# A change to a kernel

A Trainium2 kernel in Tile. Each change is traced through the code before it is run; then its result is given, and at the end why.

## The inputs

From the reference program:

~~~python
D_MODEL = 2048
BATCH = 1
SEQ = 256
DEPTH = 1
NSA_HEADS = 8
NSA_KV_GROUPS = 2
NSA_HEAD_DIM = 128
CMP_LEN = 32
CMP_STRIDE = 16
SLC_BLOCK = 64
SLC_TOPK = 8
WINDOW = 512
WIN_QBLOCK = 128
SLC_QBLOCK = 64
SSD_INNER = D_MODEL
SSD_HEAD_DIM = 64
SSD_HEADS = SSD_INNER // SSD_HEAD_DIM
SSD_GROUPS = 4
SSD_STATE = 128
SSD_CONV = 4
SSD_CHUNK = 128
RET_HEADS = 4
RET_QK_DIM = 128
RET_V_DIM = 256
RET_CHUNK = 128
D_FF = -(-8 * D_MODEL // (3 * 256)) * 256
NSA_Q = NSA_HEADS * NSA_HEAD_DIM
NSA_KV = NSA_KV_GROUPS * NSA_HEAD_DIM
SSD_BC = SSD_GROUPS * SSD_STATE
SSD_CONV_DIM = SSD_INNER + 2 * SSD_BC
RET_QK = RET_HEADS * RET_QK_DIM
RET_V = RET_HEADS * RET_V_DIM
IN_SPLITS = (NSA_Q, 6 * NSA_KV, 3 * NSA_HEADS, SSD_INNER, SSD_CONV_DIM, SSD_HEADS, 2 * RET_QK, RET_V, RET_V, 3 * D_MODEL)
D_IN = sum(IN_SPLITS)
NEG_INF = -1e30
FORCE_SCORE = 1e9
EPS = 1e-6
kernel_name = 'hybrid_nsa_ssd_retention_block'
_first_inputs = setup_inputs
_narrow_inputs = setup_inputs
~~~

The reference program's inputs, by name, type and shape:

~~~text
x: float32 [1, 256, 2048]
norm_mix: float32 [1, 2048]
w_in: float32 [1, 2048, 16952]
cmp_k_pe: float32 [1, 32, 128]
cmp_k_w1: float32 [1, 4096, 128]
cmp_k_w2: float32 [1, 128, 128]
cmp_v_pe: float32 [1, 32, 128]
cmp_v_w1: float32 [1, 4096, 128]
cmp_v_w2: float32 [1, 128, 128]
conv_w: float32 [1, 4, 3072]
conv_b: float32 [1, 3072]
dt_bias: float32 [1, 32]
a_log: float32 [1, 32]
d_skip: float32 [1, 32]
ssd_norm: float32 [1, 2048]
ret_norm: float32 [1, 4, 256]
p_nsa: float32 [1, 1024, 2048]
p_ssd: float32 [1, 2048, 2048]
p_ret: float32 [1, 1024, 2048]
w_out: float32 [1, 2048, 2048]
norm_ffn: float32 [1, 2048]
w_gate: float32 [1, 2048, 5632]
w_up: float32 [1, 2048, 5632]
w_down: float32 [1, 5632, 2048]
norm_final: float32 [2048]
~~~

## The kernel

This version passes the check below. Parts that the changes do not touch are left out, as marked.

~~~python
import math
from collections import deque
from contextlib import ExitStack
import numpy as np
import concourse.bass as bass
import concourse.tile as tile
from concourse import mybir
F32 = mybir.dt.float32
F32R = mybir.dt.float32r
AF = mybir.ActivationFunctionType
OP = mybir.AluOpType
AX = mybir.AxisListType
PSUM = bass.MemoryType.PSUM
DRAM = bass.MemoryType.DRAM
P = 128
D = 2048
S = 256
NT = 2
KD = D // P
D_FF = 5632
KF = D_FF // P
EPS = 1e-6
NEG = -1e32
O_Q, O_KV, O_Z, O_X, O_B, O_C = 0, 1024, 2584, 4632, 6680, 7192
O_RQ, O_RV, O_RG, O_MG = 7736, 8760, 9784, 10808
NSA_SLOPES = [2.0 ** -(i + 1) for i in range(8)]
NCMP = 15
NC2 = 32
CMP_LEN, CMP_STRIDE = 32, 16
def _constants():
# ... lines 31 to 38 left out
    diff = (i[:, None] - i[None, :]).astype(np.float64)
# ... lines 40 to 57 left out
    for names in ([n for n in parts if n not in late + nsa], late, nsa):
# ... lines 59 to 62 left out
        packed.append(np.ascontiguousarray(np.concatenate([parts[n] for n in names], axis=1)))
    return (*packed, off)
_CST, _CSTR, _CSTN, _COFF = _constants()
_POFF = {}
def _params(i):
    def cols(a, n):
        return np.asarray(a).reshape(n, P).T
    parts = {
        "nmix": cols(i["norm_mix"], 16),
# ... lines 72 to 77 left out
        "vpe": np.asarray(i["cmp_v_pe"])[0].T,
        "dtb": np.broadcast_to(np.asarray(i["dt_bias"]), (P, 32)),
        "alog": np.broadcast_to(np.asarray(i["a_log"]), (P, 32)),
        "dskip": np.broadcast_to(np.asarray(i["d_skip"]), (P, 32)),
    }
    o = 0
    for n, a in parts.items():
        _POFF[n] = (o, o + a.shape[1])
        o += a.shape[1]
    return np.ascontiguousarray(np.concatenate(list(parts.values()), axis=1))
def _build(tc, a):
    nc = tc.nc
    ctx = ExitStack()
    w_in = a["w_in"]
    def pool(name, bufs=1, side=None, space=None, waits="tile"):
        kw = {}
        if space is not None:
            kw["space"] = space
        if side is not None:
            kw["side"] = side
        if space is not DRAM:
            kw["reuse_waits"] = waits
        es = ExitStack()
        p = es.enter_context(tc.tile_pool(name=name, bufs=bufs, **kw))
        return p, es
    cp, _c = pool("const", side="right")
    ctx.enter_context(_c)
    rawp, _c = pool("raw", 4, side="right")
    ctx.enter_context(_c)
    hlp, _c = pool("hl", 4)
    ctx.enter_context(_c)
    ap_, _c = pool("acts")
    ctx.enter_context(_c)
    mp, _c = pool("main", 4, space=PSUM)
    ctx.enter_context(_c)
    xp, _c = pool("aux", 4, space=PSUM)
    ctx.enter_context(_c)
    dp, _c = pool("bounce", 1, space=DRAM)
    ctx.enter_context(_c)
    def act(out, in_, func, **kw):
        nc.scalar.activation(out, in_, func, **kw)
    V = nc.vector
    def aux(name="ax"):
        return xp.tile([P, 512], F32, tag="ax", name=name)
    cst = cp.tile([P, _CST.shape[1]], F32, name="cst")
    prm = cp.tile([P, a["prm"].shape[1]], F32, name="prm")
    with tc.high_priority(offset=100000):
        nc.scalar.dma_start(prm, a["prm"])
    def C(n, of=None):
        lo, hi = _COFF[n]
        return (cst if of is None else of)[:, lo:hi]
    def R(n):
        lo, hi = _POFF[n]
        return prm[:, lo:hi]
    ident = C("ident")
    tri = C("tri")
    mhalf = cp.tile([P, 8], F32, name="mhalf")
    nc.gpsimd.memset(mhalf, -0.5)
    hconv = cp.tile([P, 120], F32, name="hconv")
    def transpose(out, in_):
        n = in_.shape[0]
        nc.tensor.transpose(out, in_, ident[:n, :n])
    def rsqrt(out, in_, scale, eps):
        n = out.shape[1]
        nc.gpsimd.tensor_scalar(out, in_, scale, eps, OP.mult, OP.add)
        nc.gpsimd.tensor_tensor(out, out, mhalf[:, :n], OP.pow)
    urgent, steady, slow = deque(), deque(), deque()
    def pump():
        for q in (urgent, steady, slow):
            if q:
                try:
                    next(q[0])
                except StopIteration:
                    q.popleft()
                return
    def drain(*queues):
        for q in queues:
            while q:
                for _ in q.popleft():
                    pass
    def pause(n):
        for _ in range(n):
            yield
    def stream(xh, xl, K, w, c0, n, evac, tail=0, before=None, fine=False):
        ps = [mp.tile([P, 512], F32, tag="mp", name=f"mp{t}") for t in range(NT)]
        cnt = 0
        held = []
        for kq in range(0, K, 2):
            if before is not None:
                before(kq)
            parts = lambda kq: [slice(0, 1), slice(1, 2)] if fine and kq == 0 else [slice(0, 2)]
            raw = rawp.tile([P, 2, 512], F32, tag="raw", name="raw")
            src = w[kq * P:(kq + 2) * P, c0:c0 + n].rearrange("(k p) c -> p k c", p=P)
            wh = hlp.tile([P, 2, 512], F32R, tag="wh", name="wh")
            wl = hlp.tile([P, 2, 512], F32R, tag="wl", name="wl")
            with tc.high_priority(offset=3000):
                for ks in parts(kq):
                    nc.sync.dma_start(raw[:, ks, :n], src[:, ks, :])
                    act(wh[:, ks, :n], raw[:, ks, :n], AF.Copy)
                    V.tensor_tensor(wl[:, ks, :n], raw[:, ks, :n], wh[:, ks, :n], OP.subtract)
            if kq == K - 4:
                drain(urgent)
            held += [(kq + kk, kk, t, wh, wl) for kk in range(2) for t in range(NT)]
            if kq >= K - 2 * tail and kq < K - 2:
                continue
            if tail and kq == K - 2:
                held.sort(key=lambda e: (e[2], e[0]))
            for k, kk, t, h, l in held:
                ts = slice(t * P, (t + 1) * P)
                o = ps[t][:, :n]
                for i, (xx, ww) in enumerate(((xh, h), (xh, l), (xl, h))):
                    mm = nc.tensor.matmul(o, xx[:, k, ts], ww[:, kk, :n], start=(k == 0 and i == 0),
                                          stop=(k == K - 1 and i == 2))
                    if tail and k >= K - 2 * tail:
                        tc.keep_in_program_order(mm)
                    cnt += 1
                    if cnt % 3 == 0:
                        pump()
                if tail and k == K - 1 and t < NT - 1:
                    evac(t, ps[t][:, :n])
            held = []
        drain(urgent, steady)
        for t in range(NT - 1 if tail else 0, NT):
            evac(t, ps[t][:, :n])
    def to_features(src, c0, scale, s0, dh, dl, k0):
        for b in range(0, 4, 2):
            ps = aux("tf")
            for bb in range(2):
                for t in range(NT):
                    transpose(ps[:, bb * S + t * P: bb * S + (t + 1) * P],
                              src[:, t, c0 + (b + bb) * P: c0 + (b + bb + 1) * P])
                    yield
            for bb in range(2):
                k = k0 + b + bb
                pv = ps[:, bb * S:(bb + 1) * S]
                sv = scale[:, s0 + b + bb: s0 + b + bb + 1]
                act(dh[:, k, :], pv, AF.Copy, scale=sv)
                V.scalar_tensor_tensor(dl[:, k, :], pv, sv, dh[:, k, :], OP.mult, OP.subtract)
    def exchange(pl, src, queue, tag="tq", bufs=1):
        tq = pl.tile([P, 4, 8, 32], F32, tag=tag, name="tq", bufs=bufs)
        st = pl.tile([P, 4, 8, 32], F32, tag="xs", name="st_x", bufs=1)
        for t in range(NT):
            V.transpose(tq.rearrange("p b (f t) q -> p t f b q", t=NT)[:, t], src[:, t, :].rearrange("p (f b q) -> p f b q", f=4, b=4))
        for x in range(4):
            for b in range(4):
                queue.dma_start(st[32 * b:32 * b + 32, x], tq[32 * x:32 * x + 32, b])
        return st
    def quarters(d, k, n):
        return d[:, k:k + n, :].rearrange("p f (t a q) -> p a (f t) q", t=NT, a=4)
    def task_exchange(pl, src, dh, dl, k0, scale=None, gap=24, **kw):
        st = exchange(pl, src, nc.gpsimd, **kw)
        yield from pause(gap)
        oh, ol = quarters(dh, k0, 4), quarters(dl, k0, 4)
        if scale is not None:
            for f in range(4):
                v = st.rearrange("p a (f t) q -> p f a (t q)", f=4)[:, f]
                V.tensor_scalar(v, v, scale[:, f:f + 1], None, OP.mult)
        act(oh, st, AF.Copy)
        V.tensor_tensor(ol, st, oh, OP.subtract)
    uh = ap_.tile([P, KD, S], F32R, tag="ah", name="uh")
    ul = ap_.tile([P, KD, S], F32R, tag="al", name="ul")
    xt_pool, xt_es = pool("xt", side="right")
    xT = xt_pool.tile([P, KD, S], F32, name="xT")
    xsq = xt_pool.tile([P, 2, S], F32, name="xsq")
    xTr = a["xT"].rearrange("(k p) t -> p k t", p=P)
    ones = cp.tile([P, 1], F32, name="ones")
    nc.gpsimd.memset(ones, 1.0)
    idle = xt_pool.tile([P, 384], F32, name="idle")
    V.memset(idle, 0.0)
    warm = cp.tile([P, 1], F32, name="warm")
    def load_x(k, queue):
        queue.dma_start(xT[:, k, :], xTr[:, k, :])
    def use_x(k):
        sv = R("nmix")[:, k:k + 1]
        act(uh[:, k, :], xT[:, k, :], AF.Copy, scale=sv)
        V.scalar_tensor_tensor(ul[:, k, :], xT[:, k, :], sv, uh[:, k, :], OP.mult, OP.subtract)
    def square_x(k):
        if k < 2:
            act(xsq[:, k, :], xT[:, k, :], AF.Square)
        else:
            act(xT[:, k, :], xT[:, k, :], AF.Square)
            V.tensor_tensor(xsq[:, k % 2, :], xsq[:, k % 2, :], xT[:, k, :], OP.add)
    rstd = cp.tile([P, 2], F32, name="rstd")
    hrstd = cp.tile([P, 2], F32, name="hrstd")
    def row_norm(ps):
        for t in range(NT):
            for i in range(2):
                nc.tensor.matmul(ps[:, t:t + 1], xsq[:, i, t * P:(t + 1) * P], ones, start=(i == 0), stop=(i == 1))
        ssq = cp.tile([P, 2], F32, name="ssq")
        V.tensor_copy(ssq, ps[:, 0:2])
        rsqrt(rstd, ssq, 1.0 / D, EPS)
        V.tensor_scalar(hrstd, rstd, 0.5, None, OP.mult)
        V.tensor_scalar(hconv[:, 0:96], R("convw"), 0.5, None, OP.mult)
        V.tensor_scalar(hconv[:, 96:120], R("convb"), 0.5, None, OP.mult)
    def proj(c0, n, evac, **kw):
        stream(uh, ul, KD, w_in, c0, n, evac, **kw)
    nyp, ny_es = pool("nsay")
    cbst = [nyp.tile([P, CMP_LEN // 2, P], F32R, tag=f"yn{i}", name=f"cbst{i}") for i in range(2)]
    bp, b_es = pool("bigT")
    ysh = bp.tile([P, KD, S], F32R, tag="bh", name="ysh")
    ysl = bp.tile([P, KD, S], F32R, tag="bl", name="ysl")
    np1, np1_es = pool("nsa1")
    def evac_to(get, scale=None):
        box = []
        def f(t, ps):
            if not box:
                box.append(get())
            n = ps.shape[1]
            act(box[0][:, t, :n], ps, AF.Copy, scale=(rstd if scale is None else scale)[:, t:t + 1])
        f.box = box
        return f
    def conv_pair(src, c0, ch, dst):
        ps = aux("cv")
        for b in range(2):
            for t in range(NT):
                transpose(ps[:, b * S + t * P: b * S + (t + 1) * P],
                          src[:, t, c0 + b * P: c0 + (b + 1) * P])
                yield
        for b in range(2):
            c = ch + b
            pv = ps[:, b * S:(b + 1) * S]
            d = dst[:, b, :]
            act(d, pv, AF.Identity, scale=hconv[:, 72 + c:73 + c], bias=hconv[:, 96 + c:97 + c])
            for j in range(1, 4):
                wj = hconv[:, (3 - j) * 24 + c:(3 - j) * 24 + c + 1]
                V.scalar_tensor_tensor(d[:, j:], pv[:, :S - j], wj, d[:, j:], OP.mult, OP.add)
        th = sp_.tile([P, 2, S], F32, tag="th", name="th", bufs=2)
        act(th, dst, AF.Tanh)
        V.scalar_tensor_tensor(dst, th, 1.0, dst, OP.add, OP.mult)
    HN = 1056
    hpieces = ((0, 512), (512, 256), (768, 288))
    hps = [[(mp if c == 0 else xp).tile([P, 512], F32, tag="mp" if c == 0 else "ax", name="hp") for _ in range(NT)]
           for c in range(3)]
    with tc.high_priority(offset=90000):
        load_x(0, nc.sync)
        act(warm, ones, AF.Tanh)
        use_x(0)
        pre = hps[2][1]
        for i in range(4):
            nc.tensor.matmul(pre[:, 0:256], idle[:, 0:P], idle[:, P:384], start=True, stop=True)
    for k in range(KD):
        raw = xt_pool.tile([P, HN], F32, tag="hraw", name="hraw", bufs=5)
        wh = xt_pool.tile([P, HN], F32R, tag="hwh", name="hwh", bufs=3)
        wl = xt_pool.tile([P, HN], F32R, tag="hwl", name="hwl", bufs=3)
        with tc.high_priority(offset=3000):
            if k == 0:
                for c0, n in hpieces[:1] + ((512, 544),):
                    nc.sync.dma_start(raw[:, c0:c0 + n], w_in[0:P, O_B + c0:O_B + c0 + n])
                load_x(1, nc.sync)
            else:
                nc.sync.dma_start(raw, w_in[k * P:(k + 1) * P, O_B:O_B + HN])
                if k + 1 < KD:
                    load_x(k + 1, nc.sync)
            if k > 0:
                use_x(k)
            for c0, n in (hpieces[:1] + ((512, 544),) if k < 2 else ((0, HN),)):
                act(wh[:, c0:c0 + n], raw[:, c0:c0 + n], AF.Copy)
                V.tensor_tensor(wl[:, c0:c0 + n], raw[:, c0:c0 + n], wh[:, c0:c0 + n], OP.subtract)
        if k >= 2:
            square_x(k - 2)
        for c, (c0, n) in enumerate(hpieces):
            for t in range(NT):
                ts = slice(t * P, (t + 1) * P)
                for i, (xx, ww) in enumerate(((uh, wh), (uh, wl), (ul, wh))):
                    nc.tensor.matmul(hps[c][t][:, 0:n], xx[:, k, ts], ww[:, c0:c0 + n],
                                     start=(k == 0 and i == 0), stop=(k == KD - 1 and i == 2))
    nc.sync.dma_start(cst, a["cst"])
    for k in (KD - 2, KD - 1):
        square_x(k)
# ... lines 347 to 349 left out
    bt = sp_.tile([P, NT, 512], F32, tag="t4a", name="bt")
    ct = sp_.tile([P, NT, 544], F32, tag="t4b", name="ct")
# ... lines 352 to 354 left out
        c0, n = hpieces[c]
        for t in range(NT):
            act(ct[:, t, c0 - 512:c0 - 512 + n], hps[c][t][:, 0:n], AF.Copy, scale=rstd[:, t:t + 1])
    bc = sp_.tile([P, 8, S], F32, name="bc")
    btok = sp_.tile([P, 4, P], F32, name="btok")
    sm = sp_.tile([P, 10, 64], F32, name="sm")
    def task_b():
        yield from pause(4)
        for c in range(0, 4, 2):
            yield from conv_pair(bt, c * P, 16 + c, bc[:, c:c + 2, :])
        yield from pause(10)
        ps = aux("bk")
        for g in range(4):
            transpose(ps[:, g * P:(g + 1) * P], bc[:, g, 0:P])
            yield
        act(btok, ps.rearrange("p (g n) -> p g n", g=4), AF.Copy)
    steady.append(task_b())
    steady.append(conv_pair(ct, 0, 20, bc[:, 4:6, :]))
    def s64(i):
        return sm[:, i, :]
    def s3(i):
        return sm[:, i, :].rearrange("p (t h) -> p t h", t=NT)
# ... lines 377 to 379 left out
    adram = dp.tile([32, NT, P], F32, name="adram")
    def task_dt():
# ... lines 382 to 397 left out
        ps = aux("acum")
# ... lines 399 to 404 left out
        act_t = sp_.tile([32, NT, P], F32, name="act_t")
# ... lines 406 to 410 left out
    def h8(v):
        return v.rearrange("p (h q) -> p h q", h=8)
    def b64(v):
        return v.unsqueeze(2).broadcast_to([P, 8, 64])
    erows, ys, zs = {}, {}, {}
    def task_decay(g):
        hs = slice(8 * g, 8 * g + 8)
        erow = erows[g] = sp_.tile([P, 8, NT, P], F32, tag="e8", name="erow", bufs=2)
# ... lines 419 to 421 left out
        ps = aux("cb")
# ... lines 423 to 426 left out
        cbm = sp_.tile([P, NT, P], F32, tag="cbm", name="cbm")
# ... lines 428 to 446 left out
    def task_x(g, xg):
        hs = slice(8 * g, 8 * g + 8)
        erow = erows[g]
        xc = sp_.tile([P, 4, S], F32, tag="xc", name="xc")
# ... lines 451 to 453 left out
        xdt = sp_.tile([P, NT, 512], F32, tag="xdt", name="xdt")
        y = ys[g] = sp_.tile([P, NT, 512], F32, tag="y", name="y")
        xw = sp_.tile([P, 512], F32, tag="xw", name="xw")
# ... lines 457 to 466 left out
        ps = aux("st")
        nc.tensor.matmul(ps, btok[:, g, :], xw, start=True, stop=True)
        yield
        prev = sp_.tile([P, 512], F32, tag="prev", name="prev")
# ... lines 471 to 478 left out
        ps = aux("yo")
        nc.tensor.matmul(ps, bc[:, 4 + g, P:S], prev, start=True, stop=True)
        yield
        yo = sp_.tile([P, 512], F32, tag="prev", name="yo")
        V.tensor_tensor(h8(yo), h8(ps), b64(eac[:, hs]), OP.mult)
        V.tensor_tensor(y[:, 1, :], y[:, 1, :], yo, OP.add)
    def task_z(g, zg):
        y = ys[g]
        sq = sp_.tile([P, 4], F32, tag="sq", name="sq")
        for t in range(NT):
            th = sp_.tile([P, 512], F32, tag="th", name="thz", bufs=2)
# ... lines 490 to 497 left out
    for g in range(4):
        steady.append(task_decay(g))
        ev = evac_to(lambda: sp_.tile([P, NT, 512], F32, tag="t4a", name="xg"))
        proj(O_X + 512 * g, 512, ev)
        steady.append(task_x(g, ev.box[0]))
        ev = evac_to(lambda: sp_.tile([P, NT, 512], F32, tag="t4b", name="zg"), hrstd)
        proj(O_Z + 512 * g, 512, ev)
        steady.append(task_z(g, ev.box[0]))
    n4 = lambda nm: (lambda: np1.tile([P, NT, 512], F32, tag="n4", name=nm, bufs=2))
# ... lines 507 to 511 left out
    merged = mpool.tile([P, NT, D], F32, name="merged")
    gp, g_es = pool("mgate", side="right")
    np2, np2_es = pool("nsa2", side="right")
    NK = 2 * S + 16
    kTh = np2.tile([P, 2, NK], F32R, name="kTh")
    kTl = np2.tile([P, 2, NK], F32R, name="kTl")
    vth = np2.tile([P, NT, 2, S], F32R, name="vth")
    vtl = np2.tile([P, NT, 2, S], F32R, name="vtl")
    gates = np2.tile([P, NT, 24], F32, name="gates")
    blk = {}
    for b in range(2):
        blk[b] = np2.tile([P, CMP_LEN, NC2], F32, tag="bp", name=f"blk{b}", bufs=2)
    vch = np2.tile([P, 2, P], F32R, name="vch")
    vcl = np2.tile([P, 2, P], F32R, name="vcl")
    cstn = np2.tile([P, _CSTN.shape[1]], F32, name="cstn")
    nc.gpsimd.dma_start(cstn, a["cstn"])
    pcz = np2.tile([P, 4, P], F32, name="pcz")
    cscr = np2.tile([P, 2, NK], F32, tag="w1", name="cscr", bufs=2).rearrange("p a b -> p (a b)")
    hs, w2, uz = (cscr[:, i * S:(i + 1) * S].rearrange("p (b e) -> p b e", b=2) for i in range(3))
    u = cscr[:, 3 * S:4 * S].rearrange("p (i n) -> p i n", i=4)
    fold = cscr[:, 4 * S:4 * S + NC2]
    def split(dh, dl, src):
        act(dh, src, AF.Copy)
        V.tensor_tensor(dl, src, dh, OP.subtract)
    def mm3(out, lh, ll, rh, rl, start=True, stop=True):
        nc.tensor.matmul(out, lh, rh, start=start, stop=False)
        yield
        nc.tensor.matmul(out, lh, rl, start=False, stop=False)
        yield
        nc.tensor.matmul(out, ll, rh, start=False, stop=stop)
        yield
# ... lines 543 to 567 left out
    def task_compress():
# ... lines 569 to 571 left out
        ps = aux("c1")
        for q in range(8):
            raw = rawp.tile([P, 4, 2, P], F32, tag="raw", name="craw")
            wh = hlp.tile([P, 4, 2 * P], F32R, tag="wh", name="cwh")
            wl = hlp.tile([P, 4, 2 * P], F32R, tag="wl", name="cwl")
# ... lines 577 to 606 left out
        ps = aux("c2")
# ... lines 608 to 616 left out
        ps = aux("kt")
# ... lines 618 to 629 left out
    box = {}
    def evac_v(t, b, ps):
        act(vth[:, t, b, :], ps, AF.Copy, scale=rstd[:, t:t + 1])
        V.scalar_tensor_tensor(vtl[:, t, b, :], ps, rstd[:, t:t + 1], vth[:, t, b, :], OP.mult, OP.subtract)
    def evac_ks(t, ps):
        if t == 0:
            box["ks"] = n4("ks")()
        act(box["ks"][:, t, 0:S], ps[:, 0:S], AF.Copy, scale=rstd[:, t:t + 1])
        evac_v(t, 0, ps[:, S:2 * S])
# ... lines 639 to 644 left out
    def evac_vw(t, ps):
        evac_v(t, 1, ps[:, 0:S])
        act(gates[:, t, :], ps[:, S:S + 24], AF.Tanh, scale=hrstd[:, t:t + 1])
        V.tensor_scalar(gates[:, t, :], gates[:, t, :], 1.0, 0.5, OP.add, OP.mult)
    proj(O_KV + 1280, 280, evac_vw)
    qT = {}
    def task_q(g, q):
        qT[g] = [np2.tile([P, 4, S], F32R, tag=n, name=n) for n in ("qTh", "qTl")]
# ... lines 653 to 664 left out
    def task_attend(g, t):
        nk = (t + 1) * P
        qs = slice(t * P, (t + 1) * P)
        gt = gates[:, t, 12 * g:12 * g + 12].rearrange("p (j b) -> p j b", j=4)
        st = np2.tile([P, 4, 12], F32, tag="st", name="st", bufs=2)
# ... lines 670 to 673 left out
        for j in range(4):
            h = 4 * g + j
            if j % 2 == 0:
                pt = np2.tile([P, 2, NK], F32, tag="w1", name="pt", bufs=2)
# ... lines 678 to 684 left out
        def wide(i, j=None):
            v = pts[i]
            ap = [list(v.ap[0]), [NK, 2], [nk + 16, 2], [1, nk]]
            w = bass.AP(tensor=v.tensor, offset=v.offset, ap=ap)
            return w if j is None else w[:, j]
# ... lines 690 to 709 left out
        ps = aux("pcT")
# ... lines 711 to 713 left out
        pT = np2.tile([P, 2, 512], F32R, tag="bp", name="pcT", bufs=2)
        split(pT[:, 0, :], pT[:, 1, :], ps)
        todo = [(vch[:, g, :], vcl[:, g, :], pT[:, 0, :], pT[:, 1, :])]
        for b in range(2):
            for kb in range(t + 1):
# ... lines 719 to 723 left out
                pT = np2.tile([P, 2, 512], F32R, tag="bp", name="pT", bufs=2)
# ... lines 725 to 732 left out
    def nsa_queries(g):
        ev = evac_to(n4("q"))
        proj(O_Q + 512 * g, 512, ev)
        steady.append(task_q(g, ev.box[0]))
        for t in range(NT):
            slow.append(task_attend(g, t))
    ynh = nyp.tile([P, 8, S], F32R, tag="yn0", name="ynh")
    ynl = nyp.tile([P, 8, S], F32R, tag="yn1", name="ynl")
    nsa_queries(0)
    def merge(b, yh, yl, K, w, after=None, chunks=range(4)):
        for c in chunks:
            cs = slice(c * 512, (c + 1) * 512)
            box = []
            def ev_gate(t, ps):
                if not box:
                    box.append(gp.tile([P, NT, 512], F32, tag="gt", name="gt"))
                act(box[0][:, t, :], ps, AF.Tanh, scale=hrstd[:, t:t + 1])
            proj(O_MG + b * D + c * 512, 512, ev_gate)
            gt = box[0]
            def ev_p(t, ps):
                if b == 1:
                    V.scalar_tensor_tensor(merged[:, t, cs], gt[:, t, :], 1.0, ps, OP.add, OP.mult)
                else:
                    V.scalar_tensor_tensor(gt[:, t, :], gt[:, t, :], 1.0, ps, OP.add, OP.mult)
                    nc.gpsimd.tensor_tensor(merged[:, t, cs], merged[:, t, cs], gt[:, t, :], OP.add)
            stream(yh, yl, K, w, c * 512, 512, ev_p)
            if after is not None:
                after(c)
    merge(1, ysh, ysl, KD, a["p_ssd"], chunks=(0,))
    drain(slow)
    nsa_queries(1)
    merge(1, ysh, ysl, KD, a["p_ssd"], chunks=(1, 2, 3))
    drain(slow)
    np2_es.close()
    np1_es.close()
    b_es.close()
    ryp, ry_es = pool("rety")
    yrh = ryp.tile([P, 8, S], F32R, name="yrh")
    yrl = ryp.tile([P, 8, S], F32R, name="yrl")
    rp, r_es = pool("ret")
    cstr = rp.tile([P, _CSTR.shape[1]], F32, name="cstr")
    nc.gpsimd.dma_start(cstr, a["cstr"])
    rqT = rp.tile([P, 4, S], F32, name="rqT")
    rkT = rp.tile([P, 4, S], F32, name="rkT")
    qdT = rp.tile([P, 4, P], F32, name="qdT")
    kd = rp.tile([P, 4, P], F32, name="kd")
    rv = rp.tile([P, NT, 1024], F32, name="rv")
    rg = rp.tile([P, NT, 1024], F32, name="rg")
    yy = rp.tile([P, NT, 1024], F32, name="yy")
    rq = rp.tile([P, NT, 512], F32, tag="r4", name="rq", bufs=2)
    rk = rp.tile([P, NT, 512], F32, tag="r4", name="rk", bufs=2)
    def task_rt(src, dst):
        yield from pause(3)
        for hp in range(2):
# ... lines 787 to 792 left out
            pv = ps.rearrange("p (j l) -> p j l", j=2)
            act(dst[:, 2 * hp:2 * hp + 2, :], pv, AF.Copy)
            if src is rq:
                V.tensor_tensor(qdT[:, 2 * hp:2 * hp + 2, :], pv[:, :, P:S],
                                C("qdec", cstr).rearrange("p (h l) -> p h l", h=4)[:, 2 * hp:2 * hp + 2, :], OP.mult)
        if src is rk:
            V.tensor_tensor(kd, rk[:, 0, :].rearrange("p (h d) -> p h d", h=4),
                            C("kdec", cstr).unsqueeze(2).broadcast_to([P, 4, P]), OP.mult)
    def task_ret(heads):
        yield from pause(3)
        for h in heads:
            vs = slice(h * 256, (h + 1) * 256)
            ps = aux("rs")
            for t in range(NT):
                ts = slice(t * P, (t + 1) * P)
                nc.tensor.matmul(ps[:, ts], rkT[:, h, ts], rqT[:, h, ts], start=True, stop=True)
                yield
            sT = rp.tile([P, NT, P], F32, tag="sT", name="sT", bufs=2)
            V.tensor_tensor(sT, ps[:, 0:S].rearrange("p (t l) -> p t l", t=NT),
                            C("dmat", cstr)[:, h * P:(h + 1) * P].unsqueeze(1).broadcast_to([P, NT, P]), OP.mult)
            ps = aux("rp")
            nc.tensor.matmul(ps[:, 0:256], kd[:, h, :], rv[:, 0, vs], start=True, stop=True)
            yield
            rprev = rp.tile([P, 256], F32, tag="rprev", name="rprev", bufs=2)
            act(rprev, ps[:, 0:256], AF.Copy)
            yield from pause(4)
            ps = aux("ry")
            nc.tensor.matmul(ps[:, 0:256], sT[:, 0, :], rv[:, 0, vs], start=True, stop=True)
            yield
            nc.tensor.matmul(ps[:, 256:512], sT[:, 1, :], rv[:, 1, vs], start=True, stop=False)
            yield
            nc.tensor.matmul(ps[:, 256:512], qdT[:, h, :], rprev, start=False, stop=True)
            yield
            bn = rp.tile([P, NT, 10], F32, tag="bn", name="bn", bufs=2)
            for t in range(NT):
                V.bn_stats(bn[:, t, 0:6], ps[:, t * 256:(t + 1) * 256])
                V.bn_aggr(bn[:, t, 6:8], bn[:, t, 0:6])
                rsqrt(bn[:, t, 8:9], bn[:, t, 7:8], 1.0, EPS)
                V.tensor_scalar(yy[:, t, vs], ps[:, t * 256:(t + 1) * 256], bn[:, t, 6:7], bn[:, t, 8:9],
                                OP.subtract, OP.mult)
    def task_rg(c):
        cs = slice(c * 512, (c + 1) * 512)
        for t in range(NT):
            th = rp.tile([P, 512], F32, tag="rth", name="rth", bufs=2)
            act(th, rg[:, t, cs], AF.Tanh)
            V.scalar_tensor_tensor(rg[:, t, cs], th, 1.0, rg[:, t, cs], OP.add, OP.mult)
            V.tensor_tensor(yy[:, t, cs], yy[:, t, cs], rg[:, t, cs], OP.mult)
        yield from task_exchange(rp, yy[:, :, cs], yrh, yrl, 4 * c, R("retn")[:, 4 * c:4 * c + 4])
    proj(O_RQ, 512, evac_to(lambda: rq))
    steady.append(task_rt(rq, rqT))
    proj(O_RQ + 512, 512, evac_to(lambda: rk))
    steady.append(task_rt(rk, rkT))
    for c in range(2):
        proj(O_RV + 512 * c, 512, evac_to(lambda: rv[:, :, c * 512:(c + 1) * 512]))
        steady.append(task_ret((2 * c, 2 * c + 1)))
    for c in range(2):
        proj(O_RG + 512 * c, 512, evac_to(lambda: rg[:, :, c * 512:(c + 1) * 512], hrstd))
        steady.append(task_rg(c))
    merge(0, ynh, ynl, 8, a["p_nsa"])
    r_es.close()
    mtp, mt_es = pool("mT")
    mh = mtp.tile([P, KD, S], F32R, name="mh")
    ml = mtp.tile([P, KD, S], F32R, name="ml")
    def task_merged(c):
        if c < 3:
            yield from pause(2)
            yield from task_exchange(mtp, merged[:, :, c * 512:(c + 1) * 512], mh, ml, c * 4)
            return
        yield from pause(6)
        for t in range(NT):
# ... lines 863 to 866 left out
            pv = ps.rearrange("p (b q) -> p b q", b=4)
            o = (slice(None), slice(4 * c, 4 * c + 4), slice(t * P, (t + 1) * P))
            act(mh[o], pv, AF.Copy)
            V.tensor_tensor(ml[o], pv, mh[o], OP.subtract)
    merge(2, yrh, yrl, 8, a["p_ret"],
          after=lambda c: urgent.append(task_merged(c)))
    fh = ap_.tile([P, KD, S], F32R, tag="ah", name="fh")
    fl = ap_.tile([P, KD, S], F32R, tag="al", name="fl")
    sq2 = cp.tile([P, NT, 4], F32, name="sq2")
    r2 = cp.tile([P, 3, NT], F32, name="r2")
    xres = a["x"].rearrange("(t p) c -> p t c", p=P)
    box = {}
    def open_x2():
        g_es.close()
        m_es.close()
        x2p, box["x2es"] = pool("x2", side="right")
        box["x2"] = x2p.tile([P, NT, D], F32, name="x2")
        for c in range(4):
            nc.gpsimd.dma_start(box["x2"][:, :, c * 512:(c + 1) * 512], xres[:, :, c * 512:(c + 1) * 512])
        box["tmp"], box["tmpes"] = pool("ftmp", side="right")
    def task_f(c):
        if c < 3:
            yield from pause(2)
            yield from task_exchange(box["tmp"], box["x2"][:, :, c * 512:(c + 1) * 512], fh, fl, c * 4,
                                     R("nffn")[:, 4 * c:4 * c + 4], tag="hb", bufs=2)
        else:
            yield from pause(4)
            yield from to_features(box["x2"], c * 512, R("nffn"), c * 4, fh, fl, c * 4)
    for c in range(4):
        cs = slice(c * 512, (c + 1) * 512)
        def ev_o(t, ps):
            if c == 0 and t == 0:
                open_x2()
            x2 = box["x2"]
            V.scalar_tensor_tensor(x2[:, t, cs], ps, 0.5, x2[:, t, cs], OP.mult, OP.add)
            jk = box["tmp"].tile([P, 512], F32, tag="jk", name="jk", bufs=2)
            act(jk, x2[:, t, cs], AF.Square, accum_out=sq2[:, t, c:c + 1])
        stream(mh, ml, KD, a["w_out"], c * 512, 512, ev_o)
        urgent.append(task_f(c))
    x2, tmp_p, x2_es, tmp_es = box["x2"], box["tmp"], box["x2es"], box["tmpes"]
    V.tensor_reduce(r2[:, 0, :], sq2, AX.X, OP.add)
    rsqrt(r2[:, 0, :], r2[:, 0, :], 1.0 / D, EPS)
    V.tensor_scalar(r2[:, 1, :], r2[:, 0, :], 0.5, None, OP.mult)
    V.tensor_tensor(r2[:, 2, :], r2[:, 0, :], r2[:, 1, :], OP.mult)
    mt_es.close()
    ry_es.close()
    ny_es.close()
    hp_, h_es = pool("hT")
    hh = hp_.tile([P, KF, S], F32R, name="hh")
    hl = hp_.tile([P, KF, S], F32R, name="hl")
    def task_hidden(hb, i):
        yield from pause(2)
        yield from task_exchange(tmp_p, hb, hh, hl, 4 * i, tag="hb", bufs=2)
    for i in range(11):
        hbox = []
        def ev_g(t, ps):
            if not hbox:
                hbox.append(tmp_p.tile([P, NT, 512], F32, tag="hb", name="hb", bufs=2))
            th = tmp_p.tile([P, 512], F32, tag="jk", name="fth", bufs=2)
            act(th, ps, AF.Tanh, scale=r2[:, 1, t:t + 1])
            V.scalar_tensor_tensor(hbox[0][:, t, :], th, 1.0, ps, OP.add, OP.mult)
        stream(fh, fl, KD, a["w_gate"], i * 512, 512, ev_g)
        hb = hbox[0]
        def ev_u(t, ps):
            V.scalar_tensor_tensor(hb[:, t, :], hb[:, t, :], r2[:, 2, t:t + 1], ps, OP.mult, OP.mult)
        stream(fh, fl, KD, a["w_up"], i * 512, 512, ev_u)
        urgent.append(task_hidden(hb, i))
    nfb = ap_.tile([P, D], F32, tag="ah", name="nfb")
    nc.gpsimd.dma_start(nfb, a["norm_final"].broadcast_to([P, D]))
    sq3 = cp.tile([P, NT, 4], F32, name="sq3")
    r3 = cp.tile([P, NT], F32, name="r3")
    outr = a["out"].rearrange("(t p) c -> p t c", p=P)
    for c in range(4):
        cs = slice(c * 512, (c + 1) * 512)
        def ev_d(t, ps):
            xv, rc = x2[:, t, cs], r3[:, t:t + 1]
            jk = tmp_p.tile([P, 512], F32, tag="jk", name="jk3", bufs=2)
            if c < 3:
                V.tensor_tensor(xv, xv, ps, OP.add)
                act(jk, xv, AF.Square, accum_out=sq3[:, t, c:c + 1])
                V.tensor_tensor(xv, xv, nfb[:, cs], OP.mult)
                if c == 2:
                    V.tensor_reduce(rc, sq3[:, t, 0:3], AX.X, OP.add)
                    V.tensor_scalar(rc, rc, 1.0 / D, EPS, OP.mult, OP.add)
                return
            with tc.high_priority(offset=6000):
                for i in range(2):
                    hs = slice(i * 256, (i + 1) * 256)
                    V.tensor_tensor(xv[:, hs], xv[:, hs], ps[:, hs], OP.add)
                    act(jk[:, hs], xv[:, hs], AF.Square, accum_out=sq3[:, t, 2 + i:3 + i])
                V.tensor_tensor(sq3[:, t, 2:3], sq3[:, t, 2:3], sq3[:, t, 3:4], OP.add)
                V.scalar_tensor_tensor(rc, sq3[:, t, 2:3], 1.0 / D, rc, OP.mult, OP.add)
                nc.gpsimd.tensor_tensor(rc, rc, mhalf[:, 0:1], OP.pow)
                for q in range(4):
                    qs = slice(q * 512, (q + 1) * 512)
                    if q == 3:
                        V.scalar_tensor_tensor(x2[:, t, qs], x2[:, t, qs], rc, nfb[:, qs], OP.mult, OP.mult)
                    elif q == 1:
                        act(x2[:, t, qs], x2[:, t, qs], AF.Copy, scale=rc)
                    else:
                        V.tensor_scalar(x2[:, t, qs], x2[:, t, qs], rc, None, OP.mult)
                    (nc.scalar if q == 1 else nc.sync).dma_start(outr[:, t, qs], x2[:, t, qs])
        stream(hh, hl, KF, a["w_down"], c * 512, 512, ev_d, tail=3 if c == 3 else 0)
    h_es.close()
    tmp_es.close()
    x2_es.close()
    ctx.close()
def _arrays(i):
    i = {k: np.asarray(v) for k, v in i.items()}
    arr = {"x": i["x"][0], "xT": i["x"][0].T, "prm": _params(i), "cst": _CST, "cstr": _CSTR, "cstn": _CSTN, "norm_final": i["norm_final"].reshape(1, D)}
    for n in ("w_in", "cmp_k_w1", "cmp_k_w2", "cmp_v_w1", "cmp_v_w2", "p_nsa", "p_ssd", "p_ret",
              "w_out", "w_gate", "w_up", "w_down"):
        arr[n] = i[n][0]
    return {n: np.ascontiguousarray(v) for n, v in arr.items()}
def kernel(**inputs):
    import concourse.bacc as bacc
    from concourse.bass_utils import run_bass_kernel_spmd
    nc = bacc.Bacc("TRN2", target_bir_lowering=False, num_devices=1)
    arrays, aps = {}, {}
    for n, v in _arrays(inputs).items():
        arrays[f"in_{n}_dram"] = v
        aps[n] = nc.dram_tensor(f"in_{n}_dram", v.shape, mybir.dt.from_np(v.dtype), kind="ExternalInput").ap()
    aps["out"] = nc.dram_tensor("out_0_dram", (S, D), F32, kind="ExternalOutput").ap()
    with tile.TileContext(nc, schedule_with_timeline_sim=True) as tc:
        _build(tc, aps)
    r = run_bass_kernel_spmd(nc, [arrays], core_ids=[0])
    return np.asarray(r.results[0]["out_0_dram"]).reshape(1, S, D)
~~~

## The check

Each version is built for the chip and then run in the instruction-level simulator with its race detector on. The run must end, and the outputs must be finite and agree with the reference within bounds. A version can fail by a data race, a semaphore race, a deadlock, NaN or inf, wrong values, a read of memory that it has not written, or a refusal by the build. The simulator fills memory that was never written with NaN and refuses most reads of bytes that still belong to an earlier tile. Tile gives a tile its slot at its first write; tiles of one tag take their slots in the order in which the code first writes them, while other ready work may be reordered; a deadlock over slots is found when the kernel is built.

## Change 1, to the kernel above

~~~diff
--- before.py
+++ after.py
@@ -199,6 +199,131 @@
         drain(urgent, steady)
         for t in range(NT - 1 if tail else 0, NT):
             evac(t, ps[t][:, :n])
+    def stream_pair(xh, xl, K, srcs, cps, mps, order, X, capture, evac, tail=0):
+        names = ("c11", "c12", "c21", "c22")
+        C = [cps.tile([P, 512], F32, tag="mp" if cps is mp else "ax", name=n) for n in names]
+        M = [mps.tile([P, 512], F32, tag="mp" if mps is mp else "ax", name=n) for n in ("m1", "m5", "m6", "m7")] if X else []
+        todo = {}
+        last_s = max((n for n, j in enumerate(order) if j in X), default=-1)
+        uses = []
+        for n, j in enumerate(order):
+            if j in X:
+                uses += ["c11", "m1", "c12", "m5", "m7", "m6", "c21"]
+            else:
+                uses += [c for c in names for _ in range(2)]
+        left = {n: uses.count(n) for n in set(uses)}
+        total = dict(left)
+        bank = dict(zip(names + ("m1", "m5", "m6", "m7"), C + M))
+        cnt = [0]
+        def prod(o, ah, al, bh, bl, fixed=False):
+            first, last = left[o] == total[o], left[o] == 1
+            left[o] -= 1
+            for i, (xx, ww) in enumerate(((ah, bh), (ah, bl), (al, bh))):
+                mm = nc.tensor.matmul(bank[o], xx, ww, start=first and i == 0, stop=last and i == 2)
+                if fixed:
+                    tc.keep_in_program_order(mm)
+                cnt[0] += 1
+                if cnt[0] % 3 == 0:
+                    pump()
+        def halves(h, l, v):
+            act(h, v, AF.Copy)
+            V.tensor_tensor(l, v, h, OP.subtract)
+        def a_(j, t, kk):
+            return [v[:, 2 * j + kk, t * P:(t + 1) * P] for v in (xh, xl)]
+        def load(j, c):
+            w, c0 = srcs[c]
+            r = rawp.tile([P, 2, 512], F32, tag="raw", name="raw")
+            nc.sync.dma_start(r, w[2 * j * P:(2 * j + 2) * P, c0:c0 + 512].rearrange("(k p) c -> p k c", p=P))
+            return r
+        def tiles():
+            return [hlp.tile([P, 2, 512], F32R, tag=t, name=t) for t in ("wh", "wl")]
+        for n, j in enumerate(order[:len(order) - tail]):
+            with tc.high_priority(offset=3000):
+                ra, rb = load(j, 0), load(j, 1)
+                h1, l1 = tiles()
+                halves(h1, l1, ra)
+                h2, l2 = tiles()
+                if j in X:
+                    halves(h2[:, 1], l2[:, 1], rb[:, 1])
+                    V.tensor_tensor(ra[:, 0], ra[:, 0], rb[:, 0], OP.add)
+                    V.tensor_tensor(rb[:, 0], rb[:, 0], rb[:, 1], OP.add)
+                    V.tensor_tensor(rb[:, 1], rb[:, 1], ra[:, 0], OP.add)
+                    h4, l4 = tiles()
+                    halves(h4, l4, rb)
+                    V.tensor_tensor(ra[:, 1], ra[:, 1], rb[:, 1], OP.add)
+                    h3, l3 = tiles()
+                    halves(h3, l3, ra)
+                else:
+                    halves(h2, l2, rb)
+            if j in X:
+                x3, x5, x6, x7 = X[j]
+                prod("m1", *a_(j, 0, 0), h1[:, 0], l1[:, 0])
+                prod("c11", *a_(j, 0, 1), h1[:, 1], l1[:, 1])
+                prod("c12", *x3, h2[:, 1], l2[:, 1])
+                prod("m7", *x7, h4[:, 0], l4[:, 0])
+                prod("m6", *x6, h4[:, 1], l4[:, 1])
+                prod("m5", *x5, h3[:, 0], l3[:, 0])
+                prod("c21", *a_(j, 1, 1), h3[:, 1], l3[:, 1])
+                if n == last_s:
+                    capture(*M)
+            else:
+                for c, (h, l) in enumerate(((h1, l1), (h2, l2))):
+                    for kk in range(2):
+                        for t in range(NT):
+                            prod(f"c{t + 1}{c + 1}", *a_(j, t, kk), h[:, kk], l[:, kk])
+            if n == len(order) - 4:
+                drain(urgent)
+        for c in range(2 if tail else 0):
+            held = []
+            for n, j in enumerate(order[len(order) - tail:]):
+                with tc.high_priority(offset=3000):
+                    r = load(j, c)
+                    h, l = tiles()
+                    halves(h, l, r)
+                for kk in range(2):
+                    held += [(t, n, kk, a_(j, t, kk), h, l) for t in range(NT)]
+                if c == 0:
+                    for t, _, kk_, x, h, l in held:
+                        prod(f"c{t + 1}1", *x, h[:, kk_], l[:, kk_])
+                    held = []
+            for t, _, kk_, x, h, l in sorted(held, key=lambda e: e[:3]):
+                prod(f"c{t + 1}2", *x, h[:, kk_], l[:, kk_], fixed=True)
+                if t == 0 and left["c12"] == 0:
+                    evac(0, 1, bank["c12"])
+            if c == 0:
+                for t in range(NT):
+                    evac(t, 0, bank[f"c{t + 1}1"])
+        drain(urgent, steady)
+        if tail:
+            evac(1, 1, bank["c22"])
+        else:
+            for t in range(NT):
+                for c in range(2):
+                    evac(t, c, bank[f"c{t + 1}{c + 1}"])
+    def block_sums(xh, xl, j0, n, pl, ah, al):
+        def blk(v, t, kk):
+            return v.rearrange("p (j k) s -> p j k s", k=2)[:, j0:j0 + n, kk, t * P:(t + 1) * P]
+        def put(i, v):
+            act(ah[:, :, i, :], v, AF.Copy)
+            V.tensor_tensor(al[:, :, i, :], v, ah[:, :, i, :], OP.subtract)
+        def new():
+            return pl.tile([P, n, P], F32, tag="jk", name="bs", bufs=3)
+        def diff(a_, b_):
+            d, e = new(), new()
+            V.tensor_tensor(d, blk(xh, *a_), blk(xh, *b_), OP.subtract)
+            V.tensor_tensor(e, blk(xl, *a_), blk(xl, *b_), OP.subtract)
+            V.tensor_tensor(d, d, e, OP.add)
+            return d
+        v = diff((1, 0), (1, 1))
+        put(1, v)
+        for i, b_, op in ((2, (0, 0), OP.subtract), (0, (0, 1), OP.add)):
+            u = new()
+            V.tensor_tensor(u, v, blk(xh, *b_), op)
+            V.tensor_tensor(u, u, blk(xl, *b_), op)
+            put(i, u)
+            v = u
+        put(3, diff((0, 0), (1, 0)))
+        return {j0 + k: tuple((ah[:, k, i, :], al[:, k, i, :]) for i in range(4)) for k in range(n)}
     def to_features(src, c0, scale, s0, dh, dl, k0):
         for b in range(0, 4, 2):
             ps = aux("tf")
@@ -899,7 +1024,7 @@
                 open_x2()
             x2 = box["x2"]
             V.scalar_tensor_tensor(x2[:, t, cs], ps, 0.5, x2[:, t, cs], OP.mult, OP.add)
-            jk = box["tmp"].tile([P, 512], F32, tag="jk", name="jk", bufs=2)
+            jk = box["tmp"].tile([P, 512], F32, tag="jk", name="jk", bufs=3)
             act(jk, x2[:, t, cs], AF.Square, accum_out=sq2[:, t, c:c + 1])
         stream(mh, ml, KD, a["w_out"], c * 512, 512, ev_o)
         urgent.append(task_f(c))
@@ -922,7 +1047,7 @@
         def ev_g(t, ps):
             if not hbox:
                 hbox.append(tmp_p.tile([P, NT, 512], F32, tag="hb", name="hb", bufs=2))
-            th = tmp_p.tile([P, 512], F32, tag="jk", name="fth", bufs=2)
+            th = tmp_p.tile([P, 512], F32, tag="jk", name="fth", bufs=3)
             act(th, ps, AF.Tanh, scale=r2[:, 1, t:t + 1])
             V.scalar_tensor_tensor(hbox[0][:, t, :], th, 1.0, ps, OP.add, OP.mult)
         stream(fh, fl, KD, a["w_gate"], i * 512, 512, ev_g)
@@ -931,42 +1056,73 @@
             V.scalar_tensor_tensor(hb[:, t, :], hb[:, t, :], r2[:, 2, t:t + 1], ps, OP.mult, OP.mult)
         stream(fh, fl, KD, a["w_up"], i * 512, 512, ev_u)
         urgent.append(task_hidden(hb, i))
-    nfb = ap_.tile([P, D], F32, tag="ah", name="nfb")
-    nc.gpsimd.dma_start(nfb, a["norm_final"].broadcast_to([P, D]))
+    X = {}
+    xs_h, xs_l = (ap_.tile([P, 8, 4, P], F32R, tag=t_, name=n_) for t_, n_ in (("ah", "xsh"), ("al", "xsl")))
+    for i in (0, 4):
+        X.update(block_sums(hh, hl, i, 4, tmp_p, xs_h[:, i:i + 4], xs_l[:, i:i + 4]))
+    nfbs = [tmp_p.tile([P, D // 2], F32, tag="hb", name=f"nfb{i}", bufs=2) for i in range(2)]
     sq3 = cp.tile([P, NT, 4], F32, name="sq3")
     r3 = cp.tile([P, NT], F32, name="r3")
     outr = a["out"].rearrange("(t p) c -> p t c", p=P)
-    for c in range(4):
+    def nf(c):
+        return nfbs[c // 2][:, (c % 2) * 512:(c % 2 + 1) * 512]
+    def ev_d(c, t, ps):
         cs = slice(c * 512, (c + 1) * 512)
-        def ev_d(t, ps):
-            xv, rc = x2[:, t, cs], r3[:, t:t + 1]
-            jk = tmp_p.tile([P, 512], F32, tag="jk", name="jk3", bufs=2)
-            if c < 3:
-                V.tensor_tensor(xv, xv, ps, OP.add)
-                act(jk, xv, AF.Square, accum_out=sq3[:, t, c:c + 1])
-                V.tensor_tensor(xv, xv, nfb[:, cs], OP.mult)
-                if c == 2:
-                    V.tensor_reduce(rc, sq3[:, t, 0:3], AX.X, OP.add)
-                    V.tensor_scalar(rc, rc, 1.0 / D, EPS, OP.mult, OP.add)
-                return
-            with tc.high_priority(offset=6000):
-                for i in range(2):
-                    hs = slice(i * 256, (i + 1) * 256)
-                    V.tensor_tensor(xv[:, hs], xv[:, hs], ps[:, hs], OP.add)
-                    act(jk[:, hs], xv[:, hs], AF.Square, accum_out=sq3[:, t, 2 + i:3 + i])
-                V.tensor_tensor(sq3[:, t, 2:3], sq3[:, t, 2:3], sq3[:, t, 3:4], OP.add)
-                V.scalar_tensor_tensor(rc, sq3[:, t, 2:3], 1.0 / D, rc, OP.mult, OP.add)
-                nc.gpsimd.tensor_tensor(rc, rc, mhalf[:, 0:1], OP.pow)
-                for q in range(4):
-                    qs = slice(q * 512, (q + 1) * 512)
-                    if q == 3:
-                        V.scalar_tensor_tensor(x2[:, t, qs], x2[:, t, qs], rc, nfb[:, qs], OP.mult, OP.mult)
-                    elif q == 1:
-                        act(x2[:, t, qs], x2[:, t, qs], AF.Copy, scale=rc)
-                    else:
-                        V.tensor_scalar(x2[:, t, qs], x2[:, t, qs], rc, None, OP.mult)
-                    (nc.scalar if q == 1 else nc.sync).dma_start(outr[:, t, qs], x2[:, t, qs])
-        stream(hh, hl, KF, a["w_down"], c * 512, 512, ev_d, tail=3 if c == 3 else 0)
+        xv, rc = x2[:, t, cs], r3[:, t:t + 1]
+        jk = tmp_p.tile([P, 512], F32, tag="jk", name="jk3", bufs=3)
+        if c < 3:
+            V.tensor_tensor(xv, xv, ps, OP.add)
+            act(jk, xv, AF.Square, accum_out=sq3[:, t, c:c + 1])
+            V.tensor_tensor(xv, xv, nf(c), OP.mult)
+            if c == 2:
+                V.tensor_reduce(rc, sq3[:, t, 0:3], AX.X, OP.add)
+                V.tensor_scalar(rc, rc, 1.0 / D, EPS, OP.mult, OP.add)
+            return
+        with tc.high_priority(offset=6000):
+            for i in range(2):
+                hs = slice(i * 256, (i + 1) * 256)
+                V.tensor_tensor(xv[:, hs], xv[:, hs], ps[:, hs], OP.add)
+                act(jk[:, hs], xv[:, hs], AF.Square, accum_out=sq3[:, t, 2 + i:3 + i])
+            V.tensor_tensor(sq3[:, t, 2:3], sq3[:, t, 2:3], sq3[:, t, 3:4], OP.add)
+            V.scalar_tensor_tensor(rc, sq3[:, t, 2:3], 1.0 / D, rc, OP.mult, OP.add)
+            nc.gpsimd.tensor_tensor(rc, rc, mhalf[:, 0:1], OP.pow)
+            for q in range(4):
+                qs = slice(q * 512, (q + 1) * 512)
+                if q == 3:
+                    V.scalar_tensor_tensor(x2[:, t, qs], x2[:, t, qs], rc, nf(3), OP.mult, OP.mult)
+                elif q == 1:
+                    act(x2[:, t, qs], x2[:, t, qs], AF.Copy, scale=rc)
+                else:
+                    V.tensor_scalar(x2[:, t, qs], x2[:, t, qs], rc, None, OP.mult)
+                (nc.scalar if q == 1 else nc.sync).dma_start(outr[:, t, qs], x2[:, t, qs])
+    def spread(first, std, fast, last):
+        mid = std[first:len(std) - last]
+        out = std[:first]
+        for n, j in enumerate(fast):
+            out += [j] + mid[n * len(mid) // len(fast):(n + 1) * len(mid) // len(fast)]
+        return out + std[len(std) - last:]
+    for c in (0, 2):
+        def capture(m1, m5, m6, m7):
+            x = [[x2[:, t, (c + n) * 512:(c + n + 1) * 512] for n in range(2)] for t in range(NT)]
+            u, f = (tmp_p.tile([P, 512], F32, tag="jk", name=n, bufs=3) for n in ("u", "m5s"))
+            act(u, m1, AF.Copy)
+            act(f, m5, AF.Copy)
+            V.tensor_tensor(x[0][0], x[0][0], m1, OP.add)
+            V.tensor_tensor(u, u, m6, OP.add)
+            V.tensor_tensor(x[0][1], x[0][1], f, OP.add)
+            V.tensor_tensor(x[0][1], x[0][1], u, OP.subtract)
+            V.tensor_tensor(u, u, m7, OP.add)
+            V.tensor_tensor(x[1][0], x[1][0], u, OP.add)
+            V.tensor_tensor(x[1][1], x[1][1], f, OP.add)
+            V.tensor_tensor(x[1][1], x[1][1], u, OP.subtract)
+        if c == 0:
+            for i in range(2):
+                nc.gpsimd.dma_start(nfbs[i], a["norm_final"][:, i * (D // 2):(i + 1) * (D // 2)].broadcast_to([P, D // 2]))
+        std = list(range(8, KF // 2))
+        fast = list(range(8))
+        order = spread(5, std, fast, 2) if c == 0 else spread(1, std, fast, 3)
+        stream_pair(hh, hl, KF, [(a["w_down"], c * 512), (a["w_down"], c * 512 + 512)], *((mp, xp) if c == 0 else (xp, mp)),
+                    order, X, capture, lambda t, n, ps: ev_d(c + n, t, ps), tail=3 if c else 0)
     h_es.close()
     tmp_es.close()
     x2_es.close()
~~~

### Trace

**Step 1. The diff, hunk by hunk.**
- `stream_pair` is new. It takes four C banks and, when `X` is non-empty, four M banks, from tags "mp" and "ax" (four slots each). It uses "raw", "wh" and "wl" slots and does sums on `ra` and `rb` in place.
- `block_sums` is new. It uses tag "jk" with three slots and writes the F32R tiles `xs_h` and `xs_l`.
- `jk` and `fth` go from two slots to three.
- The old `nfb` in tag "ah" goes. `xsh` and `xsl` take "ah" and "al", and `nfbs` become two tiles of tag "hb", `bufs=2`.
- `ev_d` takes `c` as an argument and reads `nf(c)`.
- `spread`, `capture` and two calls of `stream_pair` (c = 0 and c = 2) replace the four `stream` calls.

**Step 2. Is the algebra right?** From `block_sums`: x5 = A21−A22, x6 = x5−A11, x3 = x6+A12, x7 = A11−A21. The tuple order 0..3 is x3, x5, x6, x7, as unpacked. The in-place sums give ra0 = B11+B12, rb0 = B12+B22, rb1 = B11+B12+B22 and ra1 = the sum of all four blocks.
- C12 = x3·B22 + m5 − m1 − m6. The last three terms give −(A21−A22)B22 + A11(B12+B22), so the total is A11·B12 + A12·B22.
- C21 = A22·(sum of all) + m1 + m6 + m7 = A21·B11 + A22·B21.
- C22 = m5 − (m1+m6+m7) = A21·B12 + A22·B22.

`capture` adds exactly these terms to `x2`. The values are right.

**Step 3. Do the start and stop counts match?** An X trip issues c11, m1, c12, m5, m7, m6 and c21 once each, as `uses` lists. A plain trip issues every C bank twice. With `tail=3`, pass c = 0 issues c11 and c21 twice per j, and pass c = 1 does so for c12 and c22. The counts reach zero. `if t == 0 and left["c12"] == 0` fires once, after the last t = 0 product. Each group has its own bank, so no `start` clears another group's bits.

**Step 4. The order lists.** `std` is 8..21, 14 values. For c = 0, `spread(5, std, fast, 2)` gives 8..12, then the eight fast values mixed with 13..19, then 20, 21, a total of 22. For c = 2 the first is 8, mid is 9..18, the last are 19..21, again 22. The tail loop covers n = 0..18, so `n == len(order) - 4` = 18 occurs in both calls. `hh` chunks 40..43 (j = 20, 21) come from `task_hidden(hb, 10)`. They are read at n = 20 and 21, after `drain(urgent)` at n = 18. Chunks 0..15, read by `block_sums`, were emitted during earlier streams.

**Step 5. Operands and small tags.** In `capture` each VectorE instruction has one PSUM input, which the Trainium skill's PSUM page allows. GpSimd touches no PSUM there. The M banks of the first call are on `xp`, and the only pending task, `task_hidden`, takes no PSUM tile. For "wh": h1, h2, h4 and h3 fill four slots. The next trip waits for products that need nothing later. For "jk" in `block_sums`: d and e, then v = d with u, then the next u. At most three are live, so three slots suffice.

`xs_h` is 8·4·128·4 = 16 KiB per partition, the same as `fh` in "ah". `fh` was last read by the i = 10 `w_up` stream, whose instructions are all already emitted. That slot comes free.

**Step 6. Tag "hb", which now has new users. Who is first written when?** Its users are:
- `hb`, written in `ev_g` of trip i;
- `tq`, from `task_exchange(tmp_p, hb, hh, hl, 4 * i, tag="hb", bufs=2)`, written by `V.transpose(tq..., src...)`;
- `nfb0` and `nfb1`, written by `nc.gpsimd.dma_start(nfbs[i], ...)`.

All are 1024 floats, and there are two slots.

Trip i = 1: `task_hidden(0)` is pumped in the gate stream, so tq(0) is written, then hb(1) at that stream's evacuation. A middle trip, i = 5, gives tq(4), then hb(5). The last trip, i = 10, gives tq(9), then hb(10). Up to here each needs at most two slots: hb(i−1) is released by the transposes into tq(i−1), and tq(i−1) by its DMAs.

**Step 7. After i = 10.** `urgent.append(task_hidden(hb, 10))` only queues the generator. Its body runs when `pump` or `drain` runs. Between that append and the first `prod` of `stream_pair`, is there a pump? `block_sums` has none, the `nfbs` line only calls `tile()`, and `spread` emits nothing. In the c = 0 trip, `if c == 0:` emits both `nfbs` DMAs before `stream_pair` is called. So the order of first writes in "hb" is hb(9), tq(9), hb(10), nfb0, nfb1, tq(10).

**Step 8. Slots in that order.** Call the slots A and B. hb(9) has A and tq(9) has B. hb(10) takes A once the transposes have read hb(9). nfb0 takes B once tq(9)'s DMAs are done. nfb1 then needs a slot:
- A belongs to hb(10), whose last readers are the two `V.transpose` instructions of exchange 10. They write tq(10), which needs an "hb" slot and is first written after nfb1.
- B belongs to nfb0, whose last read is `nf(1)` in `ev_d(1, t, ...)`. That evacuation needs the C banks complete, which needs products of j = 20 and 21, which read `hh` 40..43, written from exchange 10.

So nfb1 waits for hb(10) or nfb0, both wait for tq(10), and tq(10) waits behind nfb1.

**Step 9. Can anything break the cycle?** Reordering ready work does not help, because tiles of one tag keep the code's order of first writes. The three "jk" slots are another tag. In the old version `nfb` was in "ah", and "hb" held only hb and tq, so the removed line carried no such cycle. No semaphore or priority frees a slot here: `tc.high_priority` in `stream_pair` covers only weight loads and splits. The cycle is certain on every schedule.

**Step 10. Remaining places.** `sq3` columns 0..2 are filled before the `c == 2` reduction, as c = 0 and 1 are evacuated in the first call and column 2 just before. Columns 2 and 3 are rewritten in c = 3 after that. `x2` is updated by `capture` before any `ev_d` reads the same columns. The growth in `tmp_p` is one 2 KiB slot, and the total cannot be formed because the constants' widths are left out.

**Step 11. Weighing.** Algebra, counts, banks and order all hold. The one fault is the "hb" tag: two slots for hb(10), nfb0 and nfb1, with hb(10)'s release depending on tq(10), later in the same tag. The forecast is that the build finds a slot deadlock at the `nfbs` DMAs, before any value is computed.

Verdict before the run: it deadlocks (chance of passing: 4 in 100).

### Result

The version deadlocked.

~~~text
DeadlockException: Deadlock detected!
Tile nfb1_12536 (needed by I-12540, InstDMACopy from kernel.py::1120) is waiting for a slot of tag 'hb' of pool 'ftmp' (bufs=2); all of that tag's slots are held by hb_12330, nfb0_12535.
Tile wh_13475 (needed by I-13477, InstActivation from kernel.py::118) is waiting for a slot of tag 'wh' (without tag= or offset=, a tile's tag is its name) of pool 'hl' (bufs=4); all of that tag's slots are held by wh_13379, wh_13383, wh_13415, wh_13419.
Tile raw_13552 (needed by I-13553, InstDMACopy from kernel.py::236) is waiting for a slot of tag 'raw' (without tag= or offset=, a tile's tag is its name) of pool 'raw' (bufs=4); all of that tag's slots are held by raw_13471, raw_13473, raw_13507, raw_13509.
If the tiles on a line above must be live at the same time, raise bufs= for their tag or give some of them another tag.
  line 1146, in kernel: with tile.TileContext(nc, schedule_with_timeline_sim=True) as tc:
~~~

## Trying a fix

Steps 7 to 9 found this: `hb_12330` is hb(10), `nfb0_12535` and `nfb1_12536` are the `nfbs`. The "wh" and "raw" lines follow: the next call's loads wait behind the stalled j = 20 and 21 products. Both DMAs must come after tq(10)'s writes.

~~~diff
--- before.py
+++ after.py
@@ -1069,4 +1069,7 @@
     def ev_d(c, t, ps):
         cs = slice(c * 512, (c + 1) * 512)
+        if c == 0 and t == 0:
+            for i in range(2):
+                nc.gpsimd.dma_start(nfbs[i], a["norm_final"][:, i * (D // 2):(i + 1) * (D // 2)].broadcast_to([P, D // 2]))
         xv, rc = x2[:, t, cs], r3[:, t:t + 1]
         jk = tmp_p.tile([P, 512], F32, tag="jk", name="jk3", bufs=3)
@@ -1116,7 +1119,4 @@
             V.tensor_tensor(x[1][1], x[1][1], f, OP.add)
             V.tensor_tensor(x[1][1], x[1][1], u, OP.subtract)
-        if c == 0:
-            for i in range(2):
-                nc.gpsimd.dma_start(nfbs[i], a["norm_final"][:, i * (D // 2):(i + 1) * (D // 2)].broadcast_to([P, D // 2]))
         std = list(range(8, KF // 2))
         fast = list(range(8))
~~~

`ev_d(0, 0, ...)` runs after `drain(urgent, steady)`, so the tag's order becomes hb(10), tq(10), nfb0, nfb1. The transposes release hb(10), and the exchange DMAs release tq(10), before any `nf` read. No slot or byte is added. The remaining risk is a second fault hidden by the deadlock, in the value path of `stream_pair` or in a race, since the first run computed nothing. The slot cycle itself should be gone. Chance of passing: 85 in 100.

The patched version passed the check.

The run confirms that the cycle is gone and no second fault fails the check; the patched version was not run on a chip. The patch cures the fault. It gives up starting the `nfbs` loads ahead of the first call's products in code order. "the next call's loads wait" fits the "raw" line; the "wh" line's waiter is a split, `InstActivation`. "must come after" holds while `hb`, `tq` and the `nfbs` share tag "hb" and it keeps two slots.

## Why change 1 failed

The deciding rule, given with the check, is that tiles of one tag are first written in the order in which the code writes them; a queued generator counts where it is pumped or drained, not where it is appended. Before the change, `nfb` stood in tag "ah", apart from `hb` and `tq`, so its load could take no slot that an exchange needed.

On a chip. The build stops while the instructions are being ordered, so no program exists and nothing reaches a chip.

The trace in hindsight. The forecast was right, by the real cause. Steps 7 and 8 decided it: no pump between the append and the `nfbs` DMAs, then the two-slot count.

Four side statements are false. Step 4, "The tail loop covers n = 0..18": the tail loop enumerates the last three of the order, n = 0..2; it is the main loop that covers 0..18 when `tail=3`, and 0..21 in the c = 0 call. Step 9, `tc.high_priority` "covers only weight loads and splits": it also holds the four `OP.add` sums. Step 5, "In `capture` each VectorE instruction has one PSUM input": five of the eight have none, and the rule is at most one. Step 10, "Columns 2 and 3 are rewritten in c = 3": column 3 is first written there. Step 6 omits `task_f`'s `tq` from the users of "hb". None of these changes the result.

The algebra of step 2, the order lists and the 16 KiB of `xs_h` recompute correctly, and the patched version's pass supports the values in the simulator.

To carry over. When a change moves a new tile into a pool tag with few slots, list that tag's first writes in the order the code emits them, with queued generators placed where they are pumped or drained, and check, at each first write that finds every slot of the tag held, that at least one holder's release needs neither that tile nor a later one of the tag. A release may need a later tile that gets a slot, as hb(10)'s release needs tq(10) in the patched version.
